# A change to a kernel

A Trainium2 kernel in Tile for eight cores. Each change is traced through the code before it is run; then its result is given, and at the end why.

## The inputs

From the reference program:

~~~python
D_MODEL = 2048
BATCH = 1
SEQ = 256
DEPTH = 1
HEAD_DIM = 128
N_ATTN_HEADS = 8
ATTN_WIDTH = N_ATTN_HEADS * HEAD_DIM
CONV_CHANNELS = D_MODEL - ATTN_WIDTH
CONV_GROUPS = 8
MIX_WIDTH = ATTN_WIDTH + CONV_CHANNELS
IN_COLS = 3 * ATTN_WIDTH + 2 * CONV_CHANNELS
MOBA_BLOCK = 256
MOBA_TOPK = 3
Q_CHUNK = 64
CONV_WIDTH = 31
D_FF = 4 * D_MODEL
RMS_EPS = 1e-6
LN_EPS = 1e-5
kernel_name = 'hybrid_moba_conformer_layer'
_drawn_inputs = setup_float32
def setup_float32(seed: int = 0) -> dict:
    key = jax.random.key(0)
    ks = jax.random.split(key, 14)
    f32 = jnp.float32
    def nrm(k, shape, scale):
        return jax.random.normal(k, shape, f32) * scale
    def gain(k, shape):
        return 1.0 + 0.02 * jax.random.normal(k, shape, f32)
    return {
        'x': nrm(ks[0], (BATCH, SEQ, D_MODEL), 1.0),
        'g_mix_pre': gain(ks[1], (DEPTH, D_MODEL)),
        'w_in': nrm(ks[2], (DEPTH, D_MODEL, IN_COLS), D_MODEL ** -0.5),
        'b_glu': nrm(ks[3], (DEPTH, 2 * CONV_CHANNELS), 0.02),
        'w_dw': nrm(ks[4], (DEPTH, CONV_WIDTH, CONV_CHANNELS), CONV_WIDTH ** -0.5),
        'b_dw': nrm(ks[5], (DEPTH, CONV_CHANNELS), 0.02),
        'ln_conv_g': gain(ks[6], (DEPTH, CONV_CHANNELS)),
        'ln_conv_b': nrm(ks[7], (DEPTH, CONV_CHANNELS), 0.02),
        'w_out': nrm(ks[8], (DEPTH, MIX_WIDTH, D_MODEL), MIX_WIDTH ** -0.5),
        'g_mix_post': gain(ks[9], (DEPTH, D_MODEL)),
        'g_ffn_pre': gain(ks[10], (DEPTH, D_MODEL)),
        'w_ff1': nrm(ks[11], (DEPTH, D_MODEL, D_FF), D_MODEL ** -0.5),
        'w_ff2': nrm(ks[12], (DEPTH, D_FF, D_MODEL), D_FF ** -0.5),
        'g_ffn_post': gain(ks[13], (DEPTH, D_MODEL)),
    }
def setup_float32(seed=0):
    import zlib
    import numpy as np
    out = dict(_drawn_inputs(seed))
    spreads = {}
    factors = {'g_mix_pre': 3.007,
     'b_glu': 3.7,
     'ln_conv_g': 12.554,
     'ln_conv_b': 13.633,
     'g_mix_post': 3.733,
     'g_ffn_pre': 13.565,
     'g_ffn_post': 17.232,
     'b_dw': 5.899}
    for name, (base, spread) in spreads.items():
        noise = np.random.default_rng([zlib.crc32(name.encode()), seed]).standard_normal(out[name].shape)
        drawn = base * np.exp(spread * noise) if base else spread * noise
        out[name] = __import__('jax').numpy.asarray(drawn.astype(out[name].dtype))
    for name, factor in factors.items():
        out[name] = (out[name] * factor).astype(out[name].dtype)
    return out
def setup_inputs():
    return {k: jnp.asarray(v).astype(jnp.bfloat16) for k, v in setup_float32(0).items()}
~~~

## The kernel

This version passes the check below.

~~~python
import concourse.tile as tile
import concourse.bass as bass
from concourse import mybir
from concourse.libnrt import PhysicalAddress, logical_to_physical_core_id
import numpy as np
G = [list(range(8))]
ALL = ("core_a", "core_b", "hbm")
F32 = mybir.dt.float32
BF = mybir.dt.bfloat16
AF = mybir.ActivationFunctionType
OP = mybir.AluOpType
AX = mybir.AxisListType
ET = mybir.EngineType
RMS_EPS = 1e-6
LN_EPS = 1e-5
QSCALE = 128.0 ** -0.5
def input_shard_spec():
    return {
        "x": (None, None, "hbm"),
        "g_mix_pre": (None, "hbm"),
        "w_dw": (None, None, ALL),
        "b_dw": (None, ALL),
        "ln_conv_g": (None, ALL),
        "ln_conv_b": (None, ALL),
        "w_ff1": (None, None, ALL),
        "w_ff2": (None, ALL, None),
    }
def peers(arm):
    base = arm.logical - arm.logical % 8
    return [PhysicalAddress.from_phys(logical_to_physical_core_id(base + r, arm.node_id_4), node_id=arm.node_id_4)
            for r in range(8)]
def kernel(tc, ins, outs):
    nc = tc.nc
    V, A, P, T = nc.vector, nc.scalar, nc.gpsimd, nc.tensor
    out = outs[0]
    def after(inst, dep):
        tc.add_manual_dep(
            inst.ins, dep.ins.name,
            mybir.DependencyInfo(mybir.DependencyClass.Sync, mybir.DependencyReason.DATA),
            reason="load order")
        return inst
    slopes = nc.inline_tensor(
        np.repeat((2.0 ** -np.arange(1.0, 9.0))[:, None], 128, 1).astype(np.float32), name="slopes")
    with tc.sbuf_pool(name="sb", bufs=1) as sb, \
         tc.psum_pool(name="acc", bufs=4) as pacc, \
         tc.psum_pool(name="tr", bufs=1) as ptr, \
         tc.psum_pool(name="sm", bufs=3) as psm, \
         tc.manual_schedule(engines={ET.PE, ET.DVE, ET.Activation, ET.Pool, ET.SP}):
        def t_(shape, dt, name):
            return sb.tile(list(shape), dt, name=name)
        def acc():
            return pacc.tile([128, 512], F32, name="acc")
        def small():
            return psm.tile([128, 512], F32, name="sm")
        def ttr():
            return ptr.tile([128, 1024], BF, name="pt")
        xh = t_([128, 2, 1024], BF, "xh")
        xv = ins["x"][0].rearrange("(i p) d -> p i d", p=128)
        vecg = t_([8, 128], BF, "vecg")
        vecw = t_([31, 128], BF, "vecw")
        vecb = t_([5, 128], BF, "vecb")
        nc.scalar.dma_start(out=xh[:, :, 0:512], in_=xv[:, :, 0:512])
        nc.scalar.dma_start(out=vecg[:], in_=ins["g_mix_pre"][0].rearrange("(k p) -> k p", p=128))
        nc.scalar.dma_start(out=xh[:, :, 512:1024], in_=xv[:, :, 512:1024])
        nc.scalar.dma_start(out=vecw[:], in_=ins["w_dw"][0])
        pid = nc.sync.partition_id()
        par, pair = pid % 2, pid // 2
        win = t_([128, 5, 8, 256], BF, "win")
        wv = ins["w_in"][0].rearrange("(k p) c -> p k c", p=128)
        SEG = {"val": 3, "gate": 4, "k": 1, "q": 0, "v": 2}
        def load_win(s, hf):
            return nc.sync.dma_start(out=win[:, SEG[s], 4 * hf:4 * hf + 4, :],
                                     in_=wv[:, bass.ds(par * 8 + 4 * hf, 4), bass.ds(pair * 256 + SEG[s] * 1024, 256)])
        load_win("gate", 0)
        load_win("gate", 1)
        load_win("val", 0)
        load_win("val", 1)
        nc.sync.dma_start(out=vecb[0:1, :], in_=ins["b_dw"][:, :])
        nc.sync.dma_start(out=vecb[1:2, :], in_=ins["ln_conv_g"][:, :])
        nc.sync.dma_start(out=vecb[2:3, :], in_=ins["ln_conv_b"][:, :])
        nc.sync.dma_start(out=vecb[3:5, :],
                          in_=ins["b_glu"][0].rearrange("(s c) -> s c", s=2)[:, bass.ds(pid * 128, 128)])
        A.preload_act_table_set("natural_log_exp_and_others")
        slope = t_([128, 1], F32, "slope")
        vpar = V.partition_id() % 2
        identf = t_([128, 128], F32, "identf")
        ident = t_([128, 128], BF, "ident")
        P.memset(identf[:], 0.0)
        P.affine_select(out=identf[:], in_=identf[:], pattern=[[-1, 128]], compare_op=OP.not_equal,
                        fill=1.0, base=0, channel_multiplier=1)
        P.tensor_copy(ident[:], identf[:])
        onesf = t_([128, 128], F32, "onesf")
        P.memset(onesf[:], 1.0)
        ones_mean = t_([8, 128], F32, "ones_mean")
        P.memset(ones_mean[:], 1.0 / 1024)
        onesb = t_([128, 1], BF, "onesb")
        P.memset(onesb[:], 1.0)
        eps_r = t_([128, 1], F32, "eps_r")
        P.memset(eps_r[:], RMS_EPS)
        eps_l = t_([128, 1], F32, "eps_l")
        P.memset(eps_l[:], LN_EPS)
        hp = [t_([128, 158], BF, f"hp{i}") for i in range(2)]
        P.memset(hp[0][:, 0:30], 0.0)
        sel = t_([128, 144], BF, "sel")
        P.memset(sel[:], 0.0)
        dist = t_([128, 256], F32, "dist")
        perm = t_([128, 128], BF, "perm")
        sel8 = t_([8, 16, 8], BF, "sel8")
        selr = t_([128, 16], F32, "selr")
        msum = t_([128, 16, 8], F32, "msum")
        def consts2():
            P.iota(dist[:], pattern=[[1, 256]], base=-128, channel_multiplier=-1, allow_small_or_imprecise_dtypes=True)
            P.affine_select(out=dist[:], in_=dist[:], pattern=[[-1, 256]], compare_op=OP.is_ge,
                            fill=-1e30, base=128, channel_multiplier=1)
        def consts3():
            identf_ct = identf[:].rearrange("p (r t) -> p t r", t=16)
            V.tensor_reduce(out=selr[:], in_=identf_ct, axis=AX.X, op=OP.add)
            V.tensor_copy(sel[:, 7:135].rearrange("p (t c) -> p t c", c=8)[:, :, 0], selr[:])
            V.tensor_reduce(out=selr[:], in_=identf[:].rearrange("p (t c) -> p t c", c=8), axis=AX.X, op=OP.add)
            V.tensor_scalar(out=msum[:], in0=selr[:].unsqueeze(2).broadcast_to([128, 16, 8]), scalar1=1.0 / 2048,
                            scalar2=None, op0=OP.mult)
            V.tensor_copy(perm[:].rearrange("p (t c) -> p c t", c=8), ident[:].rearrange("p (c t) -> p c t", t=16))
            V.tensor_copy(sel8[:], ident[0:8, 0:8].unsqueeze(1).broadcast_to([8, 16, 8]))
        ssr = t_([128, 4], F32, "ssr")
        rvg = [t_([128, 256], BF, f"rvg{i}") for i in range(2)]
        rkq = [t_([128, 256], BF, f"rkq{i}") for i in range(2)]
        rv = [t_([128, 128], BF, f"rv{i}") for i in range(2)]
        stg = [t_([8, 256], F32, f"stg{i}") for i in range(2)]
        rb = [t_([128, 4, 512], BF, f"rb{i}") for i in range(2)]
        rf = rb
        hT = [[t_([128, 8, 128], BF, f"hT{i}{j}") for j in range(2)] for i in range(2)]
        w1 = t_([128, 2, 2, 8, 512], BF, "w1")
        fin = [w1[:, 0, i].rearrange("p c n -> p (c n)")[:, 0:2048].rearrange("p (r n) -> p r n", r=8) for i in range(2)]
        xo2 = t_([128, 2, 256], BF, "xo")
        shared = [ssr] + rvg + rkq + rv + stg + rb + hT[0] + hT[1] + [w1, xo2]
        with tc.collective(replica_groups=G, shared_outs=[s[:] for s in shared], sems=30) as cc:
            sems = list(cc.sems)
            def send(dst, src, **kw):
                s = sems.pop(0)
                inc = cc.remote_dma_broadcast_einops(dst, src, remote_sem=s, **kw)
                return cc.wait_inc(s, inc, acquire=[dst])
            class Group:
                def __init__(self, *dsts):
                    self.sem, self.inc, self.dsts = sems.pop(0), 0, dsts
                def send(self, dst, src, **kw):
                    self.inc += cc.remote_dma_broadcast_einops(dst, src, remote_sem=self.sem, **kw)
                def wait(self):
                    cc.wait_inc(self.sem, self.inc, acquire=list(self.dsts))
            def pair_send(items):
                use = [sems.pop(0) for _ in items]
                for arm in tc.SwitchCoreId([ET.Pool], n=128):
                    ps = peers(arm)
                    r = arm.logical % 8
                    q = ps[r ^ 1]
                    assert q.die_id == ps[r].die_id
                    for (dst, src), s in zip(items, use):
                        cc.remote_dma_fused([bass.RemoteDMATransfer(
                            dma_engine_mask=0xffff, src=src(r % 2),
                            dst=bass.Dst(dst, rid=q.rid, pnc=q.pnc, write_sem=s.sem))])
                for (dst, src), s in zip(items, use):
                    cc.wait_inc(s, 16, acquire=[dst])
            warm = t_([128, 512], BF, "warm")
            V.memset(warm[:], 0.0)
            def keep_warm(n):
                pw = small()
                for _ in range(n):
                    T.matmul(pw[:], lhsT=warm[:, 0:128], rhs=warm[:], start=True, stop=True)
            keep_warm(3)
            pts = [ttr(), psm.tile([128, 1024], BF, name="sm")]
            def trans(ks):
                for k in ks:
                    for i in range(2):
                        T.transpose(pts[k // 4][:, 256 * (k % 4) + 128 * i:256 * (k % 4) + 128 * i + 128],
                                    xh[:, i, 128 * k:128 * k + 128], ident[:])
            trans(range(0, 1))
            pv = small()
            T.matmul(pv[:, 0:8], lhsT=vecg[:], rhs=ident[0:8, 0:8], start=True, stop=True)
            trans(range(1, 5))
            pvw = small()
            T.matmul(pvw[:, 0:31], lhsT=vecw[:], rhs=ident[0:31, 0:31], start=True, stop=True)
            trans(range(5, 8))
            vt = t_([128, 8], F32, "vt")
            vw = t_([128, 31], F32, "vw")
            vb = t_([128, 5], F32, "vb")
            bval, bgate = vb[:, 3:4], vb[:, 4:5]
            bdw, lng, lnb = vb[:, 0:1], vb[:, 1:2], vb[:, 2:3]
            def vec_b():
                p = small()
                T.matmul(p[:, 0:5], lhsT=vecb[:], rhs=ident[0:5, 0:5], start=True, stop=True)
                V.tensor_copy(vb[:], p[:, 0:5])
            xT = t_([128, 8, 256], BF, "xT")
            ssq = t_([128, 2, 2], F32, "ssq")
            sqj = t_([128, 512], BF, "sqj")
            sqv = t_([128, 512], BF, "sqv")
            wd = t_([128, 31, 128], BF, "wd")
            taps = list(range(31))
            def build_wd(eng, n):
                for t in [taps.pop(0) for _ in range(n)]:
                    if eng is A:
                        A.activation(out=wd[:, t, :], in_=ident[:], func=AF.Copy, scale=vw[:, t:t + 1])
                    else:
                        eng.tensor_scalar(out=wd[:, t, :], in0=ident[:], scalar1=vw[:, t:t + 1], scalar2=None, op0=OP.mult)
            def sq(eng, g, i):
                xs = xh[:, i, 512 * g:512 * g + 512]
                if eng is V:
                    return V.scalar_tensor_tensor(out=sqv[:], in0=xs, scalar=1.0, in1=xs, op0=OP.mult, op1=OP.mult,
                                                  accum_out=ssq[:, g, i:i + 1])
                return A.activation(out=sqj[:], in_=xs, func=AF.Square, accum_out=ssq[:, g, i:i + 1])
            sq(V, 0, 0)
            sq(A, 0, 1)
            V.tensor_copy(vt[:], pv[:, 0:8])
            for k in range(4):
                if k == 1:
                    V.tensor_copy(vw[:], pvw[:, 0:31])
                V.tensor_scalar(out=xT[:, k, :], in0=pts[0][:, 256 * k:256 * k + 256], scalar1=vt[:, k:k + 1],
                                scalar2=None, op0=OP.mult)
            sq(A, 1, 0)
            for k in range(4, 8):
                A.activation(out=xT[:, k, :], in_=pts[1][:, 256 * (k - 4):256 * (k - 4) + 256], func=AF.Copy, scale=vt[:, k:k + 1])
            sq_last = sq(V, 1, 1)
            build_wd(P, 2)
            build_wd(V, 2)
            ssq2 = ssq[:].rearrange("p g i -> p (g i)")
            svg = [t_([128, 2, 2, 128], BF, f"svg{i}") for i in range(2)]
            skq = [t_([128, 2, 2, 128], BF, f"skq{i}") for i in range(2)]
            sv = [t_([128, 2, 128], BF, f"sv{i}") for i in range(2)]
            pvg = [None, None]
            pkq = [None, None]
            pvv = [None, None]
            def proj(p, seg, i, k0, k1, fresh=False):
                for b in range(2):
                    for k in range(k0, k1):
                        T.matmul(p[:, 256 * i + 128 * b:256 * i + 128 * b + 128],
                                 lhsT=win[:, SEG[seg], k, 128 * b:128 * b + 128], rhs=xT[:, k, 128 * i:128 * i + 128],
                                 start=((i == 0 or fresh) and b == 0 and k == 0), stop=(k == 7), skip_group_check=True)
            def proj_v(i):
                p = pvv[i] = acc()
                for k in range(8):
                    if k == 4:
                        yield None
                    T.matmul(p[:, 0:256], lhsT=xT[:, k, 128 * i:128 * i + 128], rhs=win[:, SEG["v"], k, :],
                             start=(k == 0), stop=(k == 7))
            rsb = t_([128, 256], F32, "rsb")
            rs = t_([128, 2], F32, "rs")
            lnr = t_([128, 2], F32, "lnr")
            diag = t_([128, 2, 128], F32, "diag")
            def rbc(i, n):
                return rsb[:, 128 * i:128 * i + 128].unsqueeze(1).broadcast_to([128, n, 128])
            def evac_seg(dst, p, j, i, scale=None):
                src = p[:, 256 * i:256 * i + 256].rearrange("p (b t) -> p b t", b=2)
                if scale is None:
                    return V.tensor_tensor(out=dst[:, :, j, :], in0=src, in1=rbc(i, 2), op=OP.mult)
                return V.scalar_tensor_tensor(out=dst[:, :, j, :], in0=src, scalar=scale, in1=rbc(i, 2),
                                              op0=OP.mult, op1=OP.mult)
            def evac_raw(e, i, j, p):
                src = p[:, 256 * i:256 * i + 256].rearrange("p (b t) -> p b t", b=2)
                return (A.copy if e is A else V.tensor_copy)(svg[i][:, :, j, :], src)
            def send_vg(i, js):
                sl = slice(128 * js[0], 128 * js[-1] + 128)
                pair_send([(rvg[i][:, sl], lambda b: svg[i][:, 1 - b].rearrange("p s t -> p (s t)")[:, sl])])
            pval, pgate = [None, None], [None, None]
            pgate[0] = acc()
            proj(pgate[0], "gate", 0, 0, 4, True)
            proj(pgate[0], "gate", 0, 4, 8, True)
            pval[0] = acc()
            proj(pval[0], "val", 0, 0, 8, True)
            pair_send([(ssr[:], lambda b: ssq2)])
            build_wd(P, 2)
            build_wd(A, 5)
            build_wd(V, 4)
            d = evac_raw(V, 0, 1, pgate[0])
            send_vg(0, (1,))
            build_wd(P, 2)
            after(load_win("k", 0), sq_last)
            after(load_win("k", 1), d)
            sst = t_([128, 4], F32, "sst")
            V.tensor_tensor(out=sst[:], in0=ssq2, in1=ssr[:], op=OP.add)
            V.tensor_tensor(out=sst[:, 0:2], in0=sst[:, 0:2], in1=sst[:, 2:4], op=OP.add)
            vec_b()
            pgate[1] = acc()
            proj(pgate[1], "gate", 1, 0, 4, True)
            d = evac_raw(A, 0, 0, pval[0])
            send_vg(0, (0,))
            def rms_b(i):
                prs = small()
                V.tensor_scalar(out=diag[:, i, :], in0=identf[:], scalar1=sst[:, i:i + 1], scalar2=None, op0=OP.mult)
                T.matmul(prs[:, 0:128], lhsT=onesf[:], rhs=diag[:, i, :], start=True, stop=True)
                A.activation(out=rsb[:, 128 * i:128 * i + 128], in_=prs[:, 0:128], func=AF.Ln, scale=1.0 / 2048, bias=eps_r[:])
                A.activation(out=rsb[:, 128 * i:128 * i + 128], in_=rsb[:, 128 * i:128 * i + 128], func=AF.Exp, scale=-0.5)
            rms_b(0)
            rms_b(1)
            build_wd(P, 3)
            after(load_win("q", 0), d)
            load_win("q", 1)
            load_win("v", 0)
            load_win("v", 1)
            proj(pgate[1], "gate", 1, 4, 8, True)
            vg = [t_([128, 2, 128], F32, f"vg{i}") for i in range(2)]
            eg = [t_([128, 128], F32, f"eg{i}") for i in range(2)]
            def vg_sum(i, s):
                own = svg[i][:, bass.ds(vpar, 1)].rearrange("p o s t -> p (o s) t")[:, s, :]
                V.tensor_tensor(out=vg[i][:, s, :], in0=own, in1=rvg[i][:, 128 * s:128 * s + 128], op=OP.add)
                return V.tensor_tensor(out=vg[i][:, s, :], in0=vg[i][:, s, :], in1=rsb[:, 128 * i:128 * i + 128], op=OP.mult)
            def glu(i):
                vg_sum(i, 1)
                yield V.tensor_scalar(out=eg[i][:], in0=vg[i][:, 1, :], scalar1=bgate, scalar2=-40.0, op0=OP.add, op1=OP.max)
                A.activation(out=eg[i][:], in_=eg[i][:], func=AF.Exp, scale=-1.0)
                A.activation(out=eg[i][:], in_=eg[i][:], func=AF.Ln, bias=1.0)
                yield A.activation(out=eg[i][:], in_=eg[i][:], func=AF.Exp, scale=-1.0)
                yield vg_sum(i, 0)
                yield V.scalar_tensor_tensor(out=hp[i][:, 30:158], in0=vg[i][:, 0, :], scalar=bval, in1=eg[i][:],
                                             op0=OP.add, op1=OP.mult)
            yb = [t_([128, 2, 128], BF, f"yb{i}") for i in range(2)]
            y = [t_([128, 128], F32, f"y{i}") for i in range(2)]
            st = [t_([1, 256], F32, f"st{i}") for i in range(2)]
            pcv = [None, None]
            def conv(i):
                p = pcv[i] = acc()
                for t in range(31):
                    T.matmul(p[:, 0:128], lhsT=wd[:, t, :], rhs=hp[i][:, t:t + 128], start=(t == 0), stop=(t == 30))
                    if t in (6, 18):
                        yield None
                yield None
                A.activation(out=yb[i][:, 0, :], in_=p[:, 0:128], func=AF.Identity, bias=bdw)
                yield A.activation(out=yb[i][:, 1, :], in_=p[:, 0:128], func=AF.Square, bias=bdw)
            def conv_y(i):
                V.tensor_scalar(out=y[i][:], in0=pcv[i][:, 0:128], scalar1=bdw, scalar2=None, op0=OP.add)
            def stats(i):
                p = small()
                T.matmul(p[0:1, 0:256], lhsT=onesb[:], rhs=yb[i][:].rearrange("p a t -> p (a t)"), start=True, stop=True)
                d = V.tensor_copy(st[i][:], p[0:1, 0:256])
                send(stg[i][:], st[i][:], repeat="R p f -> S (R p) f")
                return d
            def proj_k(i):
                proj(pk, "k", i, 0, 8)
            def evac_k(i):
                return evac_seg(skq[i], pk, 0, i)
            def proj_q(i):
                proj(pq, "q", i, 0, 8)
            def evac_q(i):
                return evac_seg(skq[i], pq, 1, i, QSCALE)
            def send_kqv(i):
                pair_send([(rkq[i][:], lambda b: skq[i][:, 1 - b].rearrange("p s t -> p (s t)")),
                           (rv[i][:], lambda b: sv[i][:, 1 - b])])
            kq = [t_([128, 2, 128], BF, f"kq{i}") for i in range(2)]
            vtk = [t_([128, 128], BF, f"v{i}") for i in range(2)]
            def kq_sum(i):
                own = skq[i][:, bass.ds(vpar, 1)].rearrange("p o s t -> p (o s) t")
                V.tensor_tensor(out=kq[i][:], in0=own, in1=rkq[i][:].rearrange("p (s t) -> p s t", s=2), op=OP.add)
            def v_evac(i):
                return A.activation(out=sv[i][:].rearrange("p b d -> p (b d)"), in_=pvv[i][:, 0:256], func=AF.Copy, scale=rs[:, i:i + 1])
            def v_sum(i):
                own = sv[i][:, bass.ds(vpar, 1)].rearrange("p o d -> p (o d)")
                V.tensor_tensor(out=vtk[i][:], in0=own, in1=rv[i][:], op=OP.add)
            mix = [[t_([128, 128], BF, f"mix{i}{s}") for s in range(2)] for i in range(2)]
            pbf = [None, None]
            def scores(i):
                n = 128 * (i + 1)
                ps = small()
                for b in range(i + 1):
                    T.matmul(ps[:, 128 * b:128 * b + 128], lhsT=kq[i][:, 1, :], rhs=kq[b][:, 0, :], start=True, stop=True)
                yield None
                s_ = t_([128, n], F32, f"s{i}")
                V.scalar_tensor_tensor(out=s_[:], in0=dist[:, 256 - n:256], scalar=slope[:], in1=ps[:, 0:n],
                                       op0=OP.mult, op1=OP.add)
                m_ = t_([128, 1], F32, f"m{i}")
                yield V.tensor_reduce(out=m_[:], in_=s_[:], axis=AX.X, op=OP.max, negate=True)
                sm_ = t_([128, 1], F32, f"sum{i}")
                yield A.activation(out=s_[:], in_=s_[:], func=AF.Exp, bias=m_[:], accum_out=sm_[:])
                r_ = t_([128, 1], F32, f"r{i}")
                V.reciprocal(r_[:], sm_[:])
                p_ = pbf[i] = t_([128, n], BF, f"p{i}")
                yield V.tensor_scalar(out=p_[:], in0=s_[:], scalar1=r_[:], scalar2=None, op0=OP.mult)
            def lnorm(i):
                pl = small()
                yield T.matmul(pl[:, 0:256], lhsT=ones_mean[:], rhs=stg[i][:], start=True, stop=True)
                msq = t_([128, 128], F32, f"msq{i}")
                var = t_([128, 128], F32, f"var{i}")
                yield A.activation(out=msq[:], in_=pl[:, 0:128], func=AF.Square)
                V.scalar_tensor_tensor(out=var[:], in0=msq[:], scalar=-1.0, in1=pl[:, 128:256], op0=OP.mult, op1=OP.add)
                V.tensor_scalar(out=var[:], in0=var[:], scalar1=0.0, scalar2=None, op0=OP.max)
                yield V.tensor_tensor(out=y[i][:], in0=y[i][:], in1=pl[:, 0:128], op=OP.subtract)
                A.activation(out=var[:], in_=var[:], func=AF.Ln, bias=eps_l[:])
                yield A.activation(out=var[:], in_=var[:], func=AF.Exp, scale=-0.5)
                V.scalar_tensor_tensor(out=y[i][:], in0=y[i][:], scalar=lng, in1=var[:], op0=OP.mult, op1=OP.mult)
                yield V.tensor_scalar(out=y[i][:], in0=y[i][:], scalar1=lnb, scalar2=-40.0, op0=OP.add, op1=OP.max)
                A.activation(out=msq[:], in_=y[i][:], func=AF.Exp, scale=-1.0)
                A.activation(out=msq[:], in_=msq[:], func=AF.Ln, bias=1.0)
                yield A.activation(out=msq[:], in_=msq[:], func=AF.Exp, scale=-1.0)
                yield V.tensor_tensor(out=mix[i][1][:], in0=y[i][:], in1=msq[:], op=OP.mult)
            def attend(i):
                n = 128 * (i + 1)
                pp = psm.tile([128, 1024], BF, name="sm")
                for b in range(i + 1):
                    T.transpose(pp[:, 128 * b:128 * b + 128], pbf[i][:, 128 * b:128 * b + 128], ident[:])
                yield None
                pT = t_([128, n], BF, f"pT{i}")
                yield V.tensor_copy(pT[:], pp[:, 0:n])
                po = small()
                for b in range(i + 1):
                    T.matmul(po[:, 0:128], lhsT=vtk[b][:], rhs=pT[:, 128 * b:128 * b + 128], start=(b == 0), stop=(b == i))
                yield None
                yield V.tensor_copy(mix[i][0][:], po[:, 0:128])
            def run(*gens):
                gens = list(gens)
                last = None
                while gens:
                    for g in list(gens):
                        try:
                            last = next(g)
                        except StopIteration:
                            gens.remove(g)
                return last
            wo = t_([128, 2, 2048], BF, "wo")
            spid = pid
            def load_wo(s):
                return nc.sync.dma_start(out=wo[:, s, :], in_=ins["w_out"][0][bass.ds(spid * 128 + s * 1024, 128), :])
            xo = t_([128, 2, 256], BF, "xop")
            xab = t_([64, 2, 2, 256], BF, "xab")
            gpm = t_([128, 256], BF, "gpm")
            gff = t_([128, 256], BF, "gff")
            gfp = t_([128, 256], BF, "gfp")
            def load_own():
                for b in range(2):
                    for i in range(2):
                        nc.sync.dma_start(out=xab[:, b, i, :],
                                          in_=ins["x"][0][bass.ds(pair * 32 + 16 * b + 128 * i, 16), :].rearrange("t (c n) -> c t n", c=4))
            def send_own():
                s_ = sems.pop(0)
                for arm in tc.SwitchCoreId([ET.Pool], n=128):
                    ps = peers(arm)
                    r = arm.logical % 8
                    b = r % 2
                    for w, q in ((b, ps[r]), (1 - b, ps[r ^ 1])):
                        cc.remote_dma_fused([bass.RemoteDMATransfer(
                            dma_engine_mask=0xffff, src=xab[:, w].rearrange("p i n -> p (i n)"),
                            dst=bass.Dst(xo2[64 * b:64 * b + 64].rearrange("p i n -> p (i n)"), rid=q.rid, pnc=q.pnc,
                                         write_sem=s_.sem))])
                cc.wait_inc(s_, 32, acquire=[xo2[:]])
            gv = t_([8, 3, 256], BF, "gv")
            def load_gains():
                for n, nm in enumerate(("g_mix_post", "g_ffn_pre", "g_ffn_post")):
                    nc.sync.dma_start(out=gv[:, n, :], in_=ins[nm][0].rearrange("(c n) -> c n", c=8))
            def spread_gains():
                p = small()
                for n, o in enumerate((p[:, 0:256], p[:, 256:512])):
                    T.matmul(o, lhsT=sel8[:].rearrange("g t c -> g (t c)"), rhs=gv[:, n, :], start=(n == 0), stop=True,
                             skip_group_check=True)
                yield None
                A.copy(gpm[:], p[:, 0:256])
                yield A.copy(gff[:], p[:, 256:512])
                yield V.tensor_tensor(out=gg[:], in0=gpm[:], in1=gff[:], op=OP.mult)
            def spread_last():
                p = small()
                T.matmul(p[:, 0:256], lhsT=sel8[:].rearrange("g t c -> g (t c)"), rhs=gv[:, 2, :], start=True, stop=True)
                yield None
                yield A.copy(gfp[:], p[:, 0:256])
            def pre_mid():
                p = small()
                T.matmul(p[:], lhsT=perm[:], rhs=xo2[:].rearrange("p i n -> p (i n)"), start=True, stop=True)
                yield None
                yield A.copy(xo[:].rearrange("p i n -> p (i n)"), p[:])
                yield V.tensor_tensor(out=xgf[:], in0=xo[:], in1=gff[:].unsqueeze(1).broadcast_to([128, 2, 256]), op=OP.mult)
            w1v = ins["w_ff1"][0].rearrange("(c j p) f -> p j c f", p=128, j=2)
            w2 = t_([128, 4, 8, 512], BF, "w2")
            w2v = ins["w_ff2"][0].rearrange("(k p) c -> p k c", p=128)
            def load_w1(hf, q):
                j, c0 = q // 2, 4 * (q % 2)
                return nc.sync.dma_start(out=w1[:, hf, j, c0:c0 + 4], in_=w1v[:, j, c0:c0 + 4, 512 * hf:512 * hf + 512])
            def load_w2(c, hf):
                return nc.sync.dma_start(out=w2[:, c, 4 * hf:4 * hf + 4, :],
                                         in_=w2v[:, 4 * hf:4 * hf + 4, 512 * c:512 * c + 512])
            so = [t_([128, 4, 512], BF, f"so{i}") for i in range(2)]
            pops = [None, None]
            def oproj(i, s, cs=range(4)):
                if s == 0 and cs[0] == 0:
                    pops[i] = [acc(), acc(), acc(), small()]
                for c in cs:
                    T.matmul(pops[i][c][:], lhsT=mix[i][s][:], rhs=wo[:, s, 512 * c:512 * c + 512],
                             start=(s == 0), stop=(s == 1))
            def oevac(i):
                g = Group(rb[i][:, 0:3])
                for c in range(4):
                    if c == 3:
                        g3 = Group(rb[i][:, 3])
                        g.wait()
                        g = g3
                    if c % 2:
                        e = A.copy(so[i][:, c, :], pops[i][c][:])
                    else:
                        e = V.tensor_copy(so[i][:, c, :], pops[i][c][:])
                    g.send(rb[i][:, c, :], so[i][:, c, :], rearrange="R (S t) n -> S (R t) n")
                    yield e
                g.wait()
            def rsum(py, recv, c):
                for hh in range(2):
                    off = 2 * c + hh
                    m = T.matmul(py[:, 0:256], lhsT=sel[:, 7 - off:135 - off], rhs=recv[:, c, 256 * hh:256 * hh + 256],
                                 start=(c == 0 and hh == 0), stop=(c == 3 and hh == 1))
                return m
            gg = t_([128, 256], F32, "gg")
            xgf = t_([128, 2, 256], F32, "xgf")
            yg = [t_([128, 256], F32, f"yg{i}") for i in range(2)]
            ygf = t_([128, 256], F32, "ygf")
            h = [t_([128, 256], F32, f"h{i}") for i in range(2)]
            sqo = t_([128, 256], BF, "sqo")
            ss1 = t_([128, 2], F32, "ss1")
            ss2 = t_([128, 2], F32, "ss2")
            ss3 = t_([128, 2], F32, "ss3")
            l1 = [t_([128, 2], F32, f"l1{i}") for i in range(2)]
            l2 = [t_([128, 4], F32, f"l2{i}") for i in range(2)]
            l3 = [t_([128, 2], F32, f"l3{i}") for i in range(2)]
            hg = [t_([128, 256], BF, f"hg{i}") for i in range(2)]
            fT = [t_([128, 2, 128], BF, f"fT{i}") for i in range(2)]
            msum2 = msum[:].rearrange("p t c -> p (t c)")
            pys = [None, None]
            def osum(i):
                py = pys[i] = small()
                for c in range(4):
                    if c == 3:
                        yield m
                    m = rsum(py, rb[i], c)
                yield m
                return m
            def mid(i):
                py = pys[i]
                yield A.activation(out=sqo[:], in_=py[:, 0:256], func=AF.Square, accum_out=ss1[:, i:i + 1])
                yield V.tensor_tensor(out=ygf[:], in0=py[:, 0:256], in1=gg[:], op=OP.mult)
                pm = small()
                T.matmul(pm[:, 0:1], lhsT=msum2, rhs=ss1[:, i:i + 1], start=True, stop=True)
                A.activation(out=l1[i][:, 0:1], in_=pm[:, 0:1], func=AF.Ln, bias=eps_r[:])
                A.activation(out=l1[i][:, 1:2], in_=l1[i][:, 0:1], func=AF.Exp, scale=-0.5)
                yield None
                yield V.scalar_tensor_tensor(out=hg[i][:], in0=ygf[:], scalar=l1[i][:, 1:2], in1=xgf[:, i, :], op0=OP.mult, op1=OP.add)
                pth = ttr()
                for j in range(2):
                    T.transpose(pth[:, 128 * j:128 * j + 128], hg[i][:, 128 * j:128 * j + 128], ident[:])
                for j in range(2):
                    d = (V.tensor_copy if j else A.copy)(fT[i][:, j, :].rearrange("p (c t) -> p t c", t=16),
                               pth[:, 128 * j:128 * j + 128].rearrange("p (t c) -> p t c", c=8))
                    send(hT[i][j][:], fT[i][:, j, :], repeat="R p f -> S p R f")
                yield d
                V.tensor_tensor(out=yg[i][:], in0=py[:, 0:256], in1=gpm[:], op=OP.mult)
                V.scalar_tensor_tensor(out=h[i][:], in0=yg[i][:], scalar=l1[i][:, 1:2], in1=xo[:, i, :], op0=OP.mult, op1=OP.add)
                yield A.activation(out=sqo[:], in_=h[i][:], func=AF.Square, accum_out=ss2[:, i:i + 1])
                pm2 = small()
                T.matmul(pm2[:, 0:1], lhsT=msum2, rhs=ss2[:, i:i + 1], start=True, stop=True)
                A.activation(out=l2[i][:, 0:1], in_=pm2[:, 0:1], func=AF.Ln, bias=eps_r[:])
                A.activation(out=l2[i][:, 1:2], in_=l2[i][:, 0:1], func=AF.Exp, scale=-2.0)
                yield V.tensor_scalar(out=l2[i][:, 2:3], in0=l2[i][:, 0:1], scalar1=-1.0, scalar2=None, op0=OP.mult)
            act = [t_([128, 8, 128], BF, f"act{i}") for i in range(2)]
            xhf = xh[:].rearrange("p i d -> p (i d)").bitcast(F32)
            rl = [xhf[:, 512 * b:512 * b + 512] for b in range(2)]
            def ff1(i, hf):
                bank = acc()
                for j in range(2):
                    for c in range(8):
                        rhs = hT[i][j][:, :, 16 * c:16 * c + 16]
                        for m in range(4):
                            mm = T.matmul(bank[:, 128 * m:128 * m + 128],
                                          lhsT=w1[:, hf, j, c, 128 * m:128 * m + 128], rhs=rhs,
                                          start=(j == 0 and c == 0 and m == 0), stop=(j == 1 and c == 7),
                                          skip_group_check=True)
                        if c % 4 == 3:
                            yield mm
                r_ = rl[hf]
                A.activation(out=r_, in_=bank[:], func=AF.Relu)
                yield V.tensor_tensor(out=act[i][:, 4 * hf:4 * hf + 4, :].rearrange("p m t -> p (m t)"), in0=r_, in1=r_, op=OP.mult)
            sf = so
            def ff2(i, c, grp, fine=False):
                ps = [acc(), acc()]
                def mms(hh, ms):
                    for m in ms:
                        T.matmul(ps[hh][:, 0:256], lhsT=act[i][:, m, :], rhs=w2[:, c, m, 256 * hh:256 * hh + 256],
                                 start=(m == 0), stop=(m == 7))
                def fin_(hh):
                    o = 256 * hh
                    (V.tensor_copy if hh else A.copy)(sf[i][:, c, o:o + 256], ps[hh][:, 0:256])
                    if fine:
                        grp.send(rf[i][:, c, o:o + 256], sf[i][:, c, o:o + 256], rearrange="R (S t) n -> S (R t) n")
                if fine:
                    for hh in range(2):
                        mms(hh, range(8))
                        fin_(hh)
                    return
                mms(0, range(4))
                mms(1, range(4))
                mms(0, range(4, 8))
                fin_(0)
                mms(1, range(4, 8))
                fin_(1)
                grp.send(rf[i][:, c, :], sf[i][:, c, :], rearrange="R (S t) n -> S (R t) n")
            fo = hg
            fg = ygf
            pfs = [None, None]
            def fsum(i, cs):
                if pfs[i] is None:
                    pfs[i] = small()
                for c in cs:
                    rsum(pfs[i], rf[i], c)
            def fnorm(i):
                pf = pfs[i]
                A.activation(out=sqo[:], in_=pf[:, 0:256], func=AF.Square, accum_out=ss3[:, i:i + 1])
                V.tensor_tensor(out=fg[:], in0=pf[:, 0:256], in1=gfp[:], op=OP.mult)
                yield None
                pm3 = small()
                T.matmul(pm3[:, 0:1], lhsT=msum2, rhs=ss3[:, i:i + 1], start=True, stop=True)
                A.activation(out=l3[i][:, 0:1], in_=pm3[:, 0:1], func=AF.Ln, scale=l2[i][:, 1:2], bias=eps_r[:])
                A.activation(out=l3[i][:, 1:2], in_=l3[i][:, 0:1], func=AF.Exp, scale=-0.5, bias=l2[i][:, 2:3])
                V.scalar_tensor_tensor(out=fo[i][:], in0=fg[:], scalar=l3[i][:, 1:2], in1=h[i][:], op0=OP.mult, op1=OP.add)
                for q in range(2):
                    ps = slice(64 * q, 64 * q + 64)
                    send(fin[i][ps], fo[i][ps], repeat="R p f -> S p R f")
                ov = out[0][128 * i:128 * i + 128, :].rearrange("(r t) (c n) -> t c r n", t=16, c=8)
                for q in range(2):
                    ps = slice(64 * q, 64 * q + 64)
                    nc.sync.dma_start(out=ov[8 * q:8 * q + 8].rearrange("t c r n -> (t c) r n"), in_=fin[i][ps])
            nc.sync.dma_start(out=slope[:], in_=slopes[:, :].rearrange("h p -> p h")[:, bass.ds(pid, 1)])
            load_gains()
            load_wo(0)
            load_own()
            gl0, gl1 = glu(0), glu(1)
            next(gl0)
            next(gl0)
            evac_raw(V, 1, 1, pgate[1])
            next(gl0)
            pval[1] = acc()
            proj(pval[1], "val", 1, 0, 8, True)
            build_wd(V, 1)
            next(gl0)
            build_wd(A, 3)
            build_wd(V, len(taps))
            pk = acc()
            proj(pk, "k", 0, 0, 4)
            cv0, cv1 = conv(0), conv(1)
            next(cv0)
            next(cv0)
            next(cv0)
            V.tensor_copy(hp[1][:, 0:30], hp[0][:, 128:158])
            evac_raw(V, 1, 0, pval[1])
            send_vg(1, (0, 1))
            consts2()
            consts3()
            next(gl1)
            proj(pk, "k", 0, 4, 8)
            next(cv0)
            next(cv0, None)
            stats(0)
            evac_k(0)
            pq = acc()
            proj_q(0)
            next(gl1)
            conv_y(0)
            next(gl1)
            d = evac_q(0)
            after(load_wo(1), d)
            load_w1(0, 0)
            load_w1(0, 1)
            pair_send([(rkq[0][:], lambda b: skq[0][:, 1 - b].rearrange("p s t -> p (s t)"))])
            next(gl1)
            A.activation(out=lnr[:], in_=sst[:, 0:2], func=AF.Ln, scale=1.0 / 2048, bias=eps_r[:])
            A.activation(out=rs[:], in_=lnr[:], func=AF.Exp, scale=-0.5)
            pv0, pv1 = proj_v(0), proj_v(1)
            next(pv0)
            next(pv0, None)
            v_evac(0)
            pair_send([(rv[0][:], lambda b: sv[0][:, 1 - b])])
            send_own()
            sc0, sc1 = scores(0), scores(1)
            sg, sl, pmd = spread_gains(), spread_last(), pre_mid()
            ln0, ln1 = lnorm(0), lnorm(1)
            at0, at1 = attend(0), attend(1)
            next(ln0)
            kq_sum(0)
            next(ln0)
            next(sc0)
            next(ln0)
            proj_k(1)
            next(sc0)
            next(ln0)
            next(sc0)
            next(sg)
            next(ln0)
            next(sc0)
            next(at0)
            next(at0)
            next(sg)
            evac_k(1)
            proj_q(1)
            v_sum(0)
            next(at0)
            next(cv1)
            next(cv1)
            next(at0)
            next(ln0)
            next(sg)
            evac_q(1)
            pair_send([(rkq[1][:], lambda b: skq[1][:, 1 - b].rearrange("p s t -> p (s t)"))])
            oproj(0, 0)
            next(ln0)
            oproj(0, 1)
            oe0, oe1 = oevac(0), oevac(1)
            for _ in range(4):
                d = next(oe0)
            after(load_w1(0, 2), d)
            next(oe0, None)
            next(cv1)
            next(pmd)
            kq_sum(1)
            next(cv1)
            next(cv1, None)
            next(pv1)
            d = stats(1)
            conv_y(1)
            after(load_w1(0, 3), d)
            next(pmd)
            next(sc1)
            next(pv1, None)
            v_evac(1)
            pair_send([(rv[1][:], lambda b: sv[1][:, 1 - b])])
            next(sc1)
            next(pmd)
            os0, os1 = osum(0), osum(1)
            next(os0)
            next(os0)
            m0, m1 = mid(0), mid(1)
            next(m0)
            next(m0)
            keep_warm(1)
            next(m0)
            next(sc1)
            next(ln1)
            next(m0)
            keep_warm(2)
            d = next(m0)
            after(load_w1(1, 0), d)
            load_w1(1, 1)
            next(ln1)
            next(sc1)
            keep_warm(3)
            next(at1)
            next(ln1)
            next(ln1)
            next(at1)
            v_sum(1)
            keep_warm(2)
            next(at1)
            next(at1)
            next(ln1)
            next(ln1)
            keep_warm(2)
            oproj(1, 0)
            f0, f1 = ff1(0, 0), ff1(0, 1)
            next(f0)
            next(ln1)
            oproj(1, 1)
            for _ in range(4):
                d = next(oe1)
            next(oe1, None)
            after(load_w1(1, 2), d)
            load_w1(1, 3)
            load_w2(0, 0)
            load_w2(0, 1)
            next(f0)
            next(m0)
            next(f0)
            next(f0)
            next(m0)
            next(f0)
            next(os1)
            next(os1)
            next(m1)
            next(m1)
            next(f1)
            next(m1)
            next(m1)
            next(f1)
            d = next(m1)
            after(load_w2(1, 0), d)
            load_w2(1, 1)
            load_w2(2, 0)
            load_w2(2, 1)
            load_w2(3, 0)
            load_w2(3, 1)
            next(m1)
            next(sl)
            next(sl)
            run(f1)
            g0 = Group(rf[0][:])
            ff2(0, 0, g0)
            next(m1)
            run(ff1(1, 0))
            run(ff1(1, 1))
            for c in range(1, 4):
                ff2(0, c, g0)
            g0.wait()
            g1, g2 = Group(rf[1][:, 0:3]), Group(rf[1][:, 3])
            ff2(1, 0, g1)
            fsum(0, range(4))
            fn0, fn1 = fnorm(0), fnorm(1)
            next(fn0)
            ff2(1, 1, g1)
            next(fn0, None)
            ff2(1, 2, g1)
            g1.wait()
            ff2(1, 3, g2, True)
            fsum(1, range(3))
            g2.wait()
            fsum(1, (3,))
            run(fn1)
~~~

## The check

Each version is built for the chip and then run in the instruction-level simulator with its race detector on. The run must end, and the outputs must be finite and agree with the reference within bounds. A version can fail by a data race, a semaphore race, a deadlock, NaN or inf, wrong values, a read of memory that it has not written, or a refusal by the build. The simulator fills memory that was never written with NaN and refuses most reads of bytes that still belong to an earlier tile. Tile gives a tile its slot at its first write; tiles of one tag take their slots in the order in which the code first writes them, while other ready work may be reordered; a deadlock over slots is found when the kernel is built.

## Change 1, to the kernel above

~~~diff
--- before.py
+++ after.py
@@ -628,6 +628,9 @@
             proj(pval[1], "val", 1, 0, 8, True)
             build_wd(V, 1)
             next(gl0)
+            evac_raw(A, 1, 0, pval[1])
+            send_vg(1, (0, 1))
+            consts2()
             build_wd(A, 3)
             build_wd(V, len(taps))
             pk = acc()
@@ -637,29 +640,26 @@
             next(cv0)
             next(cv0)
             V.tensor_copy(hp[1][:, 0:30], hp[0][:, 128:158])
-            evac_raw(V, 1, 0, pval[1])
-            send_vg(1, (0, 1))
-            consts2()
+            next(gl1)
             consts3()
-            next(gl1)
             proj(pk, "k", 0, 4, 8)
             next(cv0)
             next(cv0, None)
             stats(0)
+            next(gl1)
+            A.activation(out=lnr[:], in_=sst[:, 0:2], func=AF.Ln, scale=1.0 / 2048, bias=eps_r[:])
+            A.activation(out=rs[:], in_=lnr[:], func=AF.Exp, scale=-0.5)
             evac_k(0)
             pq = acc()
             proj_q(0)
-            next(gl1)
-            conv_y(0)
-            next(gl1)
             d = evac_q(0)
+            pair_send([(rkq[0][:], lambda b: skq[0][:, 1 - b].rearrange("p s t -> p (s t)"))])
             after(load_wo(1), d)
             load_w1(0, 0)
             load_w1(0, 1)
-            pair_send([(rkq[0][:], lambda b: skq[0][:, 1 - b].rearrange("p s t -> p (s t)"))])
+            conv_y(0)
             next(gl1)
-            A.activation(out=lnr[:], in_=sst[:, 0:2], func=AF.Ln, scale=1.0 / 2048, bias=eps_r[:])
-            A.activation(out=rs[:], in_=lnr[:], func=AF.Exp, scale=-0.5)
+            next(gl1)
             pv0, pv1 = proj_v(0), proj_v(1)
             next(pv0)
             next(pv0, None)
@@ -670,8 +670,8 @@
             sg, sl, pmd = spread_gains(), spread_last(), pre_mid()
             ln0, ln1 = lnorm(0), lnorm(1)
             at0, at1 = attend(0), attend(1)
+            kq_sum(0)
             next(ln0)
-            kq_sum(0)
             next(ln0)
             next(sc0)
             next(ln0)
@@ -679,31 +679,31 @@
             next(sc0)
             next(ln0)
             next(sc0)
-            next(sg)
             next(ln0)
             next(sc0)
+            proj_q(1)
+            next(ln0)
+            v_sum(0)
             next(at0)
             next(at0)
-            next(sg)
-            evac_k(1)
-            proj_q(1)
-            v_sum(0)
             next(at0)
-            next(cv1)
-            next(cv1)
             next(at0)
             next(ln0)
             next(sg)
-            evac_q(1)
-            pair_send([(rkq[1][:], lambda b: skq[1][:, 1 - b].rearrange("p s t -> p (s t)"))])
             oproj(0, 0)
-            next(ln0)
             oproj(0, 1)
             oe0, oe1 = oevac(0), oevac(1)
             for _ in range(4):
                 d = next(oe0)
             after(load_w1(0, 2), d)
             next(oe0, None)
+            next(sg)
+            evac_k(1)
+            evac_q(1)
+            pair_send([(rkq[1][:], lambda b: skq[1][:, 1 - b].rearrange("p s t -> p (s t)"))])
+            next(sg)
+            next(cv1)
+            next(cv1)
             next(cv1)
             next(pmd)
             kq_sum(1)
~~~

### Trace

1. Hunks in the diff's order.
- Hunk 1: `evac_raw(A, 1, 0, pval[1])`, `send_vg(1, (0, 1))` and `consts2()` come earlier, and the evacuation changes engine (svg[1], rvg[1], dist).
- Hunk 2: `next(gl1)`, lnr/rs, `conv_y(0)` and the rkq[0] send change places around evac_k(0)/evac_q(0).
- Hunk 3: `kq_sum(0)` goes before the first `next(ln0)`.
- Hunk 4: sg steps, evac_k(1), evac_q(1), the rkq[1] send and two `next(cv1)` go after oevac(0); proj_q(1) goes earlier. This touches tags "acc" (4 banks) and "sm" (3 banks).

2. Hunk 1: is svg[1] complete before it is sent? Column group 1 is written by `evac_raw(V, 1, 1, pgate[1])` and group 0 by the new ACT copy, both before `send_vg`. ScalarE may read fp32 PSUM and write bf16 SBUF. pval[1] has had all 16 matmuls by then. Tile derives the waits on both writers from tile accesses, so this closes.

3. Hunk 2: glu(1) has four yields. The new code gives one `next(gl1)` before consts3, one after stats(0), and two after conv_y(0), making four. Hence hp[1][:, 30:158] is written before cv1 starts. The lnr/rs pair reads sst, written far earlier by V, and rs is read only by v_evac(0) later. conv_y(0) writes y[0] before ln0's third step, the subtract. Step counts and producers agree.

4. Hunk 3: kq_sum(0) reads rkq[0] and skq[0]. The send with its `cc.wait_inc(s, 16, acquire=[dst])` was emitted before it. Nothing it needs comes from lnorm.

5. Hunk 4, generator counts. ln0 has seven yields; the calls are two, one, one, one, one (after proj_q(1)), and one (after attend), seven in all. So mix[0][1] is written before oproj(0, 1). sc0 gets four steps and at0 four, so mix[0][0] is written before oproj(0, 0). sg gets its three: one before oproj, two after oevac. The counts hold.

6. Hunk 4, acc slots. First writes in order: pgate0, pval0, pgate1, pval1, pk, pcv0, pq, pvv0. The first four tiles are finished by the evac_raw calls. pcv0 ends at conv_y(0) and pvv0 at v_evac(0). What of pk and pq? `proj_k(1)` and `proj_q(1)` write columns 256:512 of those same tiles, and their last readers are evac_k(1) and evac_q(1).
Before the change both evacuations stood above `oproj(0, 0)`: pcv1 plus three pops tiles took the four freed banks. After it, both stand below `next(oe0, None)`. At oproj(0, 0), pk and pq are still live.

7. Does oproj(0, 0) fit? It makes `pops[i] = [acc(), acc(), acc(), small()]`. Live banks are pk and pq, so two are free, for c=0 and c=1 at best. At c=2 the third acc tile needs a fifth bank and must wait for evac_k(1) or evac_q(1). If slots were strictly rotated, pops[0][0] would meet pk's bank and stop even sooner.

8. Can V reach evac_k(1) meanwhile? Before it on DVE stands oevac(0): c=0 does `V.tensor_copy(so[i][:, c, :], pops[i][c][:])`. That reads pops[0][0] after its closing matmul, `stop=(s == 1)`, which is in oproj(0, 1). On PE, oproj(0, 1) follows all four matmuls of oproj(0, 0), including the blocked c=2. Thus PE c=2 waits for a release by evac_k(1); evac_k(1) is queued behind the V copy of c=0; that copy waits for PE's s=1, c=0, queued behind c=2.
`tc.manual_schedule(engines={ET.PE, ET.DVE, ...})` names both engines, so their code order is taken as fixed. The Trainium skill states that VectorE is strict FIFO and that TensorE's matmuls run in program order, so nothing at run time breaks the cycle either.

9. Does the sm tag add anything? sg's p stays live across oproj until the A copies, beside pops[0][3]. ps, pl and po are finished by then, so at most two of three banks are held, which closes. The cv1 move only delays pcv1; it came after the point already stuck.

10. Weighing: hunks 1 to 3 close on their writers and counts. The acc cycle of steps 6 to 8 depends on no timing, since five acc tiles would have to live in four banks, and it would be met when slots are assigned at build. Only a scheduler that lifted evac_k(1) above oevac's copies could avoid it, which manual scheduling speaks against. The forecast is a deadlock.

Verdict before the run: it deadlocks (chance of passing: 5 in 100).

### Result

The version deadlocked.

~~~text
concourse.bass_interp.DeadlockException: Deadlock detected!
Tile acc_1655 (needed by I-1659, InstMatmult from kernel.py::479) is waiting for a slot of tag 'acc' (without tag= or offset=, a tile's tag is its name) of pool 'acc' (bufs=4); all of that tag's slots are held by acc_1028, acc_1653, acc_1654, acc_956.
If the tiles on a line above must be live at the same time, raise bufs= for their tag or give some of them another tag.
Core 0, ins I-1660, InstMatmult from kernel.py::479 deadlocked waiting for instruction I-1659, InstMatmult from kernel.py::479 to start in instruction I-1660
Core 0, ins I-1661, InstMatmult from kernel.py::479 deadlocked waiting for instruction I-1660, InstMatmult from kernel.py::479 to start in instruction I-1661
Core 0, ins I-1665, InstTensorCopy from kernel.py::491 deadlocked waiting for instruction I-1661, InstMatmult from kernel.py::479 to complete in instruction I-1665
Core 0, ins I-1666, InstRemoteDMABroadcastHostgenTriggerAnt from kernel.py::146 deadlocked waiting for instruction I-1665, InstTensorCopy from kernel.py::491 to complete in instruction I-1666
Core 0, ins I-1667, InstTensorCopy from kernel.py::489 deadlocked waiting for instructio
~~~

## Trying a fix

Steps 6 to 8 found it. acc_1655 is the third pops tile; acc_1653 and acc_1654 are the first two, acc_956 and acc_1028 pk and pq. I-1665 is the copy of step 8. One bank must be released before `oproj(0, 0)`; `evac_k(1)` there suffices.

~~~diff
--- before.py
+++ after.py
@@ -691,4 +691,5 @@
             next(ln0)
             next(sg)
+            evac_k(1)
             oproj(0, 0)
             oproj(0, 1)
@@ -699,5 +700,4 @@
             next(oe0, None)
             next(sg)
-            evac_k(1)
             evac_q(1)
             pair_send([(rkq[1][:], lambda b: skq[1][:, 1 - b].rearrange("p s t -> p (s t)"))])
~~~

With pk released, pq and three pops tiles fill exactly four acc banks. The next acc tile, pcv1, comes after `evac_q(1)` and the oevac copies, so no fifth is needed. In tag sm, the tile of sg and pops[0][3] take two of three banks. `evac_k(1)` needs only rsb and the finished `proj_k(1)`, and the send of skq[1] still follows both evacuations. A fault hidden in the reordered sends remains possible but unlikely. Chance of passing: 91 in 100.

The patched version passed the check.

The run confirms that one released bank suffices; the patched version was not run on a chip, and no hunk was tested alone. The patch cures the fault. It gives up one moved line: `evac_k(1)` stands ahead of the oevac copies again, as in the passing kernel. "One bank must be released" is too strong: tag "sm" has a third slot free there, which could hold the third pops tile of block 0.

## Why change 1 failed

The rule comes from the message and the code: tiles of one PSUM tag that are live together may not outnumber its `bufs`. Both token blocks use the same pk and pq, so each lives until its second evacuation. In the passing kernel both of those evacuations stood above `oproj(0, 0)`, which left pcv1 and three pops tiles for the four slots.

On a chip. The build stops while the instructions are being ordered, so no program exists and nothing reaches a chip.

The trace in hindsight. The forecast of a deadlock was right, and by the real cause. Steps 6 to 8 decided it.

Step 3 is false in "rs is read only by v_evac(0) later": `v_evac` uses `rs[:, i:i + 1]`, and `v_evac(1)` reads it too. The verdict does not depend on it.

The generator counts recompute: four for glu, seven for ln0, four each for sc0 and at0, three for sg.

Step 7's "strictly rotated" case was a guess; the message shows two pops tiles placed and the third blocked. Step 8's fixed order under `manual_schedule` was an inference, and step 10 left a reordering scheduler open; the deadlock settles that no such rescue occurred. Step 10's "Only a scheduler that lifted evac_k(1)" is too narrow: `evac_q(1)` lifted above those copies would have released a bank too, as step 7 says. The patched version passes with `evac_q(1)` still below the oevac copies, so moving one of the two evacuations was harmless to the slots; moving both was the fault.

To carry over. When a change moves the last reader of a PSUM tile below code that takes new tiles of the same tag, count the live tiles against `bufs` at that point, and check whether the freeing reader queues behind work that needs the blocked tile.
